# A change to a kernel

A Trainium2 kernel in Tile. Each change is traced through the code before it is run; then its result is given, and at the end why.

## The inputs

From the reference program:

~~~python
D_MODEL = 1024
BATCH = 1
SEQ = 512
DEPTH = 1
MEM_LEN = 256
MLA_HEADS = 8
QK_NOPE = 64
QK_ROPE = 32
V_HEAD = 64
Q_LORA = 256
KV_LORA = 256
ROPE_THETA = 10000.0
Q_BLOCK = 128
S5_GROUP_CH = 16
S5_WIDTH = 512
S5_GROUPS = S5_WIDTH // S5_GROUP_CH
S5_STATE = 64
DT_MIN = 1e-3
DT_MAX = 1e-1
XATTN_HEADS = 4
XATTN_HEAD_DIM = 128
N_EXPERTS = 64
TOP_K = 8
N_EXPERT_GROUPS = 8
TOPK_GROUPS = 4
EXPERT_FF = 256
SHARED_FF = 256
ROUTED_SCALE = 2.5
MOE_BLOCK = 128
LN_EPS = 1e-5
RMS_EPS = 1e-6
DEEPNORM_ALPHA = (2.0 * DEPTH) ** 0.25
DEEPNORM_BETA = (8.0 * DEPTH) ** -0.25
IN_SIZES = (Q_LORA, KV_LORA, QK_ROPE, S5_WIDTH, D_MODEL, D_MODEL)
IN_WIDTH = sum(IN_SIZES)
IN_OFFSETS = tuple(int(v) for v in np.cumsum(IN_SIZES)[:-1])
kernel_name = "hybrid_mla_s5_gated_deepnorm_moe"
_first_inputs = setup_inputs
_narrow_inputs = setup_inputs
~~~

## The kernel

This version passes the check below. Parts that the changes do not touch are left out, as marked.

~~~python
import math
from contextlib import ExitStack
import numpy as np
import concourse.bass as bass
from concourse import mybir
from concourse._compat import with_exitstack
from concourse.masks import make_identity
F32 = mybir.dt.float32
F32R = mybir.dt.float32r
F16 = mybir.dt.float16
BF16 = mybir.dt.bfloat16
I32 = mybir.dt.int32
AF = mybir.ActivationFunctionType
OP = mybir.AluOpType
# ... lines 15 to 17 left out
P = 128
T = 512
NT = T // P
D = 1024
KD = D // P
MEM = 256
NMT = MEM // P
# ... lines 25 to 31 left out
GI = 16
STEP = 4
CHUNKS = T // STEP
XH = 4
NE = 64
NG = 8
# ... lines 38 to 41 left out
RMS_EPS = 1e-6
# ... lines 43 to 45 left out
O_Q = 0
O_KV = 256
O_KR = 512
O_U = 544
# ... lines 50 to 62 left out
def layer(ctx, tc, x, mem, positions, w_in, q_norm_g, kv_norm_g, w_uq, w_ukv, w_mla_o,
# ... lines 64 to 67 left out
    V, S, G, PE = nc.vector, nc.scalar, nc.gpsimd, nc.tensor
    def dump(name, ap):
        if DBG is not None and name in DBG:
            nc.sync.dma_start(DBG[name], ap.bitcast(F32) if ap.dtype == F32R else ap)
    const = ctx.enter_context(tc.tile_pool(name="const", bufs=1))
    ring = ctx.enter_context(tc.tile_pool(name="ring", bufs=1))
    keep = ctx.enter_context(tc.tile_pool(name="keep", bufs=1))
    psum = ctx.enter_context(tc.tile_pool(name="psum", bufs=1, space=PSUM))
    dram = ctx.enter_context(tc.tile_pool(name="scratch", bufs=1, space=DRAM))
    def acc(name):
        return psum.tile([P, 512], F32, tag="acc", bufs=4, name=name)
    def aux(name):
        return psum.tile([P, 512], F32, tag="aux", bufs=2, name=name)
    def trp(name):
        return psum.tile([P, 512], F32, tag="tr", bufs=2, name=name)
    def load(src, name, shape, place=None):
        pool, tag, bufs = place or (ring, "wraw", 2)
        t = pool.tile([P, 2048], F32, tag=tag, bufs=bufs, name=name)
        a, b = shape
# ... lines 87 to 103 stand in the diff
    def project(units, outs, lhs, rhs):
        n = sum(z[0].shape[1] for z in units)
        k0 = 0
        for u in units:
            kn = u[0].shape[1]
            for i, o in enumerate(outs):
                for k in range(kn):
                    lh, ll = lhs(i, k0 + k, u[0][:, k], u[1][:, k])
                    rh, rl = rhs(i, k0 + k, u[0][:, k], u[1][:, k])
                    mm3(o, lh, ll, rh, rl, k0 + k == 0, k0 + k == n - 1)
            k0 += kn
    def cols_of(m):
        return slice(m * P, (m + 1) * P)
    def by_weight(i, k, h, l):
        return h[:, cols_of(i)], l[:, cols_of(i)]
    def whole(i, k, h, l):
        return h, l
    def mm3(o, lh, ll, rh, rl, start, stop):
        PE.matmul(o, lh, rh, start=start, stop=False)
        PE.matmul(o, lh, rl, start=False, stop=False)
        PE.matmul(o, ll, rh, start=False, stop=stop)
    def rsqrt(name, v, eps):
        n = v.shape[1]
        w = const.tile([P, 4, 4], F32, tag="rsq", bufs=4, name=name)
        ve, y, t = w[:, 0, :n], w[:, 1, :n], w[:, 2, :n]
        yi = w[:, 3, :n]
        V.tensor_scalar(ve, v, float(eps), None, OP.add)
        V.tensor_single_scalar(yi.bitcast(I32), ve.bitcast(I32), 1, OP.arith_shift_right)
        V.tensor_scalar(y.bitcast(I32), yi.bitcast(I32), -1.0, float(0x5F3759DF), OP.mult, OP.add)
        for _ in range(3):
            if n == 1:
                V.scalar_tensor_tensor(t, y, ve, y, OP.mult, OP.mult)
            else:
                V.tensor_tensor(t, y, y, OP.mult)
                V.tensor_tensor(t, t, ve, OP.mult)
            V.tensor_scalar(t, t, -0.5, 1.5, OP.mult, OP.add)
            V.tensor_tensor(y, y, t, OP.mult)
        return y
    ident = const.tile([P, P], F32, name="ident")
# ... lines 143 to 147 left out
    G.affine_select(out=causal, in_=causal, compare_op=OP.is_ge, fill=-BIG, base=0,
                    pattern=[[-1, P]], channel_multiplier=1)
# ... lines 150 to 156 left out
    xh = keep.tile([P, KD, T], F32R, tag="big", bufs=2, name="xh")
    xl = keep.tile([P, KD, T], F32R, tag="big", bufs=2, name="xl")
# ... lines 159 to 166 left out
    rows = const.tile([52, P], F32, name="rows")
    r0 = 0
    COL = {}
    for nm, a in (("q", q_norm_g), ("kv", kv_norm_g), ("l1g", ln1_g), ("l1b", ln1_b), ("mg", mem_ln_g),
                  ("mb", mem_ln_b), ("l2g", ln2_g), ("l2b", ln2_b)):
        n = a.shape[1] // P
# ... lines 173 to 175 left out
    tp = trp("rowst")
    PE.transpose(tp[:, :52], rows[:52, :], ident[:52, :52])
    cols = const.tile([P, 52], F32, name="cols")
    V.tensor_copy(cols, tp[:, :52])
    def col(nm, k):
        return cols[:, COL[nm] + k:COL[nm] + k + 1]
# ... lines 182 to 190 stand in the diff
    inv_row = const.tile([1, P], F32, name="inv_row")
    G.memset(inv_row, 0.0)
    inv = np.float32(10000.0) ** (-np.arange(0, ROPE, 2, dtype=np.float32) / np.float32(ROPE))
    for i in range(ROPE // 2):
        G.memset(inv_row[:, 64 + i:P:16], float(inv[i]))
    G.tensor_scalar(inv_row[:, 96:112], inv_row[:, 96:112], -1.0, None, OP.mult)
    trn_row = const.tile([1, P], F32, name="trn_row")
    G.memset(trn_row, 0.0)
    G.memset(trn_row[:, 64:96], 0.25)
    rc = const.tile([P, 2], F32, name="rope_cols")
    tp = trp("ropec")
    PE.transpose(tp[:, 0:1], inv_row, ident[:1, :1])
    PE.transpose(tp[:, 1:2], trn_row, ident[:1, :1])
    V.tensor_copy(rc, tp[:, 0:2])
    def reduce_angle(ang, k, turn):
        V.tensor_scalar(k, ang, 1.0 / TWO_PI, turn, OP.mult, OP.add)
        V.tensor_scalar(k, k, MAGIC, None, OP.add)
        V.tensor_scalar(k, k, MAGIC, None, OP.subtract)
# ... lines 209 to 216 stand in the diff
    V.tensor_scalar(ang[h64], ang[h64], rc[h64, 0:1], None, OP.mult)
    rk = posi.bitcast(F32)
    reduce_angle(ang[h64], rk[h64], rc[h64, 1:2])
    ph = const.tile([P, 1], F32, name="phase")
    V.tensor_scalar(ph, rc[:, 1:2], TWO_PI, None, OP.mult)
    V.tensor_scalar(ang[h64], ang[h64], ph[h64], PI_MAX, OP.add, OP.min)
    V.tensor_scalar(ang[h64], ang[h64], -PI_MAX, None, OP.max)
    S.activation(cs[h64], ang[h64], AF.Sin)
# ... lines 225 to 230 stand in the diff
    ldt = s5.tile([GI, 2], F32, name="ldt")
    G.dma_start(ldt, s5_log_dt[0].rearrange("(a b) -> a b", b=2))
    V.tensor_copy(nat[:, 2, :].rearrange("p (a b) -> p a b", a=2), ldt.unsqueeze(2).to_broadcast([GI, 2, 64]))
    tp = trp("s5p")
    PE.transpose(tp[:, 0:GI], nat[:, 0, :], ident[:GI, :GI])
    PE.transpose(tp[:, GI:2 * GI], nat[:, 1, :], ident[:GI, :GI])
    PE.transpose(tp[:, 2 * GI:3 * GI], nat[:, 2, :], ident[:GI, :GI])
    sp = s5.tile([P, 16, GI], F32, name="sp")
# ... lines 239 to 241 left out
    V.tensor_copy(sp[:, 0:3, :], tp[:, 0:3 * GI].rearrange("p (a b) -> p a b", a=3))
# ... lines 243 to 301 left out
    NI = 8
# ... lines 303 to 325 left out
    for c, src in ((0, s5_c_re), (1, s5_c_im)):
# ... lines 327 to 330 left out
        tp = trp(f"cstT{c}")
        for n in range(4):
            PE.transpose(tp[:, n * P:(n + 1) * P], cn[:, n].rearrange("p a b -> p (a b)"), ident)
        tv = tp.rearrange("p (a b h) -> p a b h", b=2, h=16)
# ... lines 335 to 366 left out
    for Q in range(4):
# ... lines 368 to 377 left out
        pkc = aux(f"pkc{Q}")
# ... lines 379 to 383 left out
        ks = s5.tile([P, QG, 16], F32, tag="ks", bufs=2, name=f"ks{Q}")
        V.tensor_copy(ks, kc)
        for b in range(2):
            r = slice(b * 64, b * 64 + 32)
            dv = dsb.rearrange("p (a b h) -> p a b h", b=2, h=16)[r, qs, b, :]
            t = tmp3[r, :QG * 16].rearrange("p (a b) -> p a b", a=QG)
            V.tensor_tensor(t, dv, dmask[r].unsqueeze(1).to_broadcast([32, QG, 16]), OP.mult)
            V.tensor_tensor(ks[r], ks[r], t, OP.add)
        for b in range(2):
# ... lines 393 to 404 stand in the diff
        for k in range(4):
            gi = 4 * n + k
            PE.transpose(tp[:, k * P:(k + 1) * P], ujs[:, 2 * gi:2 * gi + 2].rearrange("p a b c -> p (a b c)"), ident)
        (S.copy if n % 2 else V.tensor_copy)(U[:, 4 * n:4 * n + 4].rearrange("p a i j -> p a j i"),
                                             tp.rearrange("p (a j i) -> p a j i", a=4, i=NI))
    ys = s5.tile([P, STEP, 2 * GI, 16], F32, tag="uy", name="ys")
    for hf in range(2):
        gs = slice(hf * HG, (hf + 1) * HG)
        vv = s5.tile([P, 2, HG, NI + 1, NJ], F32, tag="vv", name=f"vv{hf}")
        V.memset(vv[:, :, :, 0, :], 0.0)
        for qu in range(2):
            Q = 2 * hf + qu
            for c in range(2):
                pv = aux(f"pv{Q}{c}")
# ... lines 419 to 454 left out
        for qu in range(2):
            Q = 2 * hf + qu
            w = factors(Q, 1, cst, -1, f"om{Q}")
            om = ims[Q].rearrange("p c g (b s h) -> p c g b s h", b=2, h=16)
            for b, r in enumerate(halves):
                for c in range(2):
                    (S.copy if b else G.tensor_copy)(om[r, c, :, b], w[r, c])
            py = aux(f"py{Q}")
            for k in range(QG):
                o = py[:, k * P:(k + 1) * P]
                PE.matmul(o, U[:, Q * QG + k].rearrange("p i j -> p (i j)"), tzs[Q][:, :, :, k, :], start=True, stop=False)
                for c in range(2):
                    PE.matmul(o, vv[:, c, qu * QG + k, 0:NI, :].rearrange("p i j -> p (i j)"),
                              ims[Q][:, c, k, :], start=False, stop=(c == 1))
# ... lines 469 to 496 stand in the diff
    for a, b in ((96, 80), (112, 64), (32, 16), (48, 0)):
        V.tensor_copy(krw[:, :, a:a + 16], krw[:, :, b:b + 16].bitcast(F32))
    pk = aux("pk")
    for k in range(KD):
# ... lines 501 to 507 stand in the diff
    S.copy(kr2[64:96], kr[96:128])
    S.copy(kr2[96:128], kr[64:96])
    V.tensor_tensor(kr[h64], kr[h64], kr2[h64], OP.add)
    dump("kr", kr[h64])
    def gates():
        sg = []
        for i, c0 in enumerate((O_GA, O_GA + 512, O_GB, O_GB + 512)):
            wg = w_cols(c0, f"wg{i}")
            pg = [acc(f"pg{i}{m}") for m in range(4)]
            project(wg, pg, by_weight, lambda m, k, h, l: (xh[:, k, :], xl[:, k, :]))
            for m in range(4):
                g = c2(f"sg{i}{m}")
                S.activation(g, pg[m], AF.Sigmoid)
                sg.append(g)
        return sg
    sg = gates()
    yT = keep.tile([P, 2, 4, T], F32R, tag="big", bufs=2, name="yT")
    for n in range(4):
        tp = trp(f"yT{n}")
        for s in range(STEP):
            PE.transpose(tp[:, s * P:(s + 1) * P], ys[:, s, 8 * n:8 * n + 8, :].rearrange("p g h -> p (g h)"), ident)
        for s in range(STEP):
            src = tp[:, s * P:(s + 1) * P].rearrange("p (i j) -> p i j", i=NI)
            h, l = (yT[:, z, n, :].rearrange("p (j i s) -> p s i j", i=NI, s=STEP)[:, s] for z in range(2))
            split(h, l, src)
    s5k.close()
    dump("yT", yT)
    at_stack = ExitStack()
    att = at_stack.enter_context(tc.tile_pool(name="att", bufs=1))
# ... lines 537 to 542 stand in the diff
        split(uh[:, k, :, 0:96], ul[:, k, :, 0:96], wr[:, k])
        for z in (uh, ul):
            G.tensor_copy(z[:, k, :, 96:112], z[:, k, :, 80:96].bitcast(F32))
            G.tensor_copy(z[:, k, :, 112:128], z[:, k, :, 64:80].bitcast(F32))
    wr = load(w_ukv[0].rearrange("(k p) n -> p k n", p=P), "wukv", (2, 1024)).rearrange("p k (h z c) -> p k h z c", h=HEADS, z=2)
    kvh, kvl = (z.rearrange("p (v k) (h c) -> p v k h c", v=2, h=HEADS) for z in hilo("wukv", (4, 512)))
    for v in range(2):
        for k in range(2):
            split(kvh[:, v, k], kvl[:, v, k], wr[:, k, :, v, :])
    vt = att.tile([P, NT, HEADS * VH], F32, name="vt")
    for t in range(NT):
        pv = acc(f"pvv{t}")
        for k in range(2):
            a, b = (z[:, 1, k].rearrange("p h c -> p (h c)") for z in (kvh, kvl))
            mm3(pv, cT[:, 0, 2 + k, t * P:(t + 1) * P], cT[:, 1, 2 + k, t * P:(t + 1) * P], a, b, k == 0, k == 1)
# ... lines 558 to 583 left out
        S.activation(pr, ps, AF.Exp, bias=st[:, 1:2], scale=scale, accum_out=st[:, 2:3])
        V.reciprocal(st[:, 3:4], st[:, 2:3])
        V.tensor_scalar(pr, pr, st[:, 3:4], None, OP.mult)
    aT = keep.tile([P, 2, 4, T], F32R, tag="big", bufs=2, name="aT")
    heads(0)
    for hp in range(HEADS // 2):
        if hp + 1 < HEADS // 2:
            heads(hp + 1)
        po = aux(f"po{hp}")
        for j in range(2):
            h = 2 * hp + j
            pt = att.tile([P, NT, NT, P], F32, tag="pt", bufs=2, name=f"pt{h}")
            for qb in range(NT):
                n = (qb + 1) * P
                ps = acc(f"ps{h}{qb}")
                PE.matmul(ps[:, :n], qT[h][:, qb * P:(qb + 1) * P], kT[h][:, :n], start=True, stop=False)
                PE.matmul(ps[:, n - P:n], identb, causal, start=False, stop=True)
                pr = att.tile([P, T], F32, tag="pr", bufs=2, name=f"pr{h}{qb}")
                softmax(att, f"sm{h}{qb}", ps[:, :n], n, 96.0 ** -0.5, pr[:, :n])
                tp = trp(f"prT{h}{qb}")
                for kb in range(qb + 1):
                    PE.transpose(tp[:, kb * P:(kb + 1) * P], pr[:, kb * P:(kb + 1) * P], ident)
                (S.copy if qb % 2 else V.tensor_copy)(pt[:, qb, 0:qb + 1, :],
                                                      tp[:, :n].rearrange("p (a b) -> p a b", b=P))
            for kb in range(NT):
                PE.matmul(po[j * 64:j * 64 + 64, kb * P:], vt[:, kb, h * VH:(h + 1) * VH], pt[:, kb:, kb, :],
# ... lines 610 to 620 stand in the diff
        G.dma_start(a, x[0, t * P:(t + 1) * P, :])
        xr.append(a)
    def residual(w_list, kn, lh, ll, name, scale):
        for nh in range(2):
            w = w_list(nh)
            pr = [acc(f"{name}{nh}{t}") for t in range(NT)]
            project(w, pr, lambda t, k, h, l: (lh(k, t), ll(k, t)), whole)
            for t in range(NT):
                V.scalar_tensor_tensor(xr[t][:, nh * 512:(nh + 1) * 512], xr[t][:, nh * 512:(nh + 1) * 512], scale, pr[t],
                                       OP.mult, OP.add)
    def normalize(a, name):
        st = const.tile([P, 2, 6], F32, tag="bn", bufs=4, name=name + "s")
        mv = const.tile([P, 2], F32, tag="mv", bufs=4, name=name + "m")
# ... lines 634 to 638 left out
    def transposed(a, name, g, b, h, l, pool):
        for q in range(2):
            tp = trp(f"{name}T{q}")
            tf = pool.tile([P, 4, P], F32, tag="tf", bufs=2, name=f"{name}f{q}")
            for k in range(4):
                kk = 4 * q + k
                PE.transpose(tp[:, k * P:(k + 1) * P], a[:, kk * P:(kk + 1) * P], ident)
            for k in range(4):
                kk = 4 * q + k
                S.activation(tf[:, k, :], tp[:, k * P:(k + 1) * P], AF.Identity, scale=col(g, kk), bias=col(b, kk))
            V.tensor_copy(h[:, 4 * q:4 * q + 4, :], tf)
            V.tensor_tensor(l[:, 4 * q:4 * q + 4, :], tf, h[:, 4 * q:4 * q + 4, :].bitcast(F32), OP.subtract)
    def affine_rows(g, b, scale, name, pool):
        o = []
        for i, src in enumerate((g, b)):
            t = pool.tile([P, D], F32, tag="gb", bufs=2, name=f"{name}{i}")
            nc.sync.dma_start(t, src[0:1, :].to_broadcast([P, D]))
            if scale != 1.0:
# ... lines 657 to 700 stand in the diff
    for t in range(NT):
        normalize(xr[t], f"ln1_{t}")
        transposed(xr[t], f"x1_{t}", "l1g", "l1b", x1h[:, :, t * P:(t + 1) * P], x1l[:, :, t * P:(t + 1) * P], post)
        G.tensor_tensor(xr[t], xr[t], ga, OP.mult)
        G.tensor_tensor(xr[t], xr[t], ba, OP.add)
    dump("x1h", x1h)
    dump("x1l", x1l)
# ... lines 708 to 714 stand in the diff
    project(w, [z[:, :MEM] for z in pk], by_weight, lambda m, k, h, l: (mmT[:, 0, k, :], mmT[:, 1, k, :]))
    for m in range(XH):
        S.copy(kx[:, m, :], pk[m][:, :MEM])
    w = w_half(w_kv, 512, "wxv")
    pv = [acc(f"pxv{t}") for t in range(NMT)]
    project(w, pv, lambda t, k, h, l: (mmT[:, 0, k, cols_of(t)], mmT[:, 1, k, cols_of(t)]), whole)
    for t in range(NMT):
        S.copy(vx[:, t, :], pv[t])
    w_q = w_xq[0].rearrange("(k p) n -> p k n", p=P)
    w = w_half(w_q, 0, "wxq")
    qx = []
# ... lines 726 to 735 stand in the diff
            tp = trp(f"pxT{m}{tt}")
            ps = acc(f"pxs{m}{tt}")
            for j in range(2):
                t = 2 * tt + j
                PE.matmul(ps[:, j * MEM:(j + 1) * MEM], qx[m][:, t * P:(t + 1) * P], kx[:, m, :], start=True, stop=True)
            for j in range(2):
                t = 2 * tt + j
                pr = post.tile([P, MEM], F32, tag="prx", bufs=2, name=f"prx{m}{t}")
                softmax(post, f"smx{m}{t}", ps[:, j * MEM:(j + 1) * MEM], MEM, 128.0 ** -0.5, pr)
                for b in range(NMT):
                    PE.transpose(tp[:, (2 * b + j) * P:(2 * b + j + 1) * P], pr[:, b * P:(b + 1) * P], ident)
            (S.copy if tt else V.tensor_copy)(pt[:, :, 2 * tt * P:(2 * tt + 2) * P],
                                              tp.rearrange("p (b j) -> p b j", b=NMT))
# ... lines 749 to 758 stand in the diff
        for nh in range(2):
            po = acc(f"pxr{t}{nh}")
            for k in range(XH):
# ... lines 762 to 767 stand in the diff
    ga, ba = affine_rows(ln2_g, ln2_b, 1.0, "ln2", post)
    for t in range(NT):
        normalize(xr[t], f"ln2_{t}")
        transposed(xr[t], f"x2_{t}", "l2g", "l2b", x2h[:, :, t * P:(t + 1) * P], x2l[:, :, t * P:(t + 1) * P], post)
        G.tensor_tensor(xr[t], xr[t], ga, OP.mult)
        G.tensor_tensor(xr[t], xr[t], ba, OP.add)
# ... lines 774 to 797 stand in the diff
                    channel_multiplier=0)
    tri = rt.tile([P, P], BF16, name="tri")
    G.memset(tri, 0.0)
    G.affine_select(out=tri, in_=tri, compare_op=OP.is_ge, fill=1.0, base=0, pattern=[[-1, P]], channel_multiplier=1)
    ones = rt.tile([P, P], BF16, name="ones")
    G.memset(ones, 1.0)
    bias = rt.tile([P, NE], F32, name="bias")
# ... lines 805 to 822 stand in the diff
    V.tensor_tensor(sel, sc, bias.unsqueeze(1).to_broadcast([P, NT, NE]), OP.add)
    dump("sel", sel)
    sg8 = sel.rearrange("p t (g c) -> p (t g) c", c=8)
    two = rt.tile([P, NT * NG, 28], F32, name="two")
    o = 0
    for d in range(1, 8):
        V.tensor_tensor(two[:, :, o:o + 8 - d], sg8[:, :, 0:8 - d], sg8[:, :, d:8], OP.add)
# ... lines 830 to 844 stand in the diff
    gm = r4("gm", NG)
    V.tensor_scalar(gm, grk, 3.5, None, OP.is_lt)
    gneg = r4("gneg", NG)
    V.tensor_scalar(gneg, gm, -1.0, BIG, OP.add, OP.mult)
    gmb = gm.rearrange("p t g -> p (t g)").unsqueeze(2).to_broadcast([P, NT * NG, 8])
    gnb = gneg.rearrange("p t g -> p (t g)").unsqueeze(2).to_broadcast([P, NT * NG, 8])
# ... lines 851 to 877 left out
    V.tensor_tensor(wgt, wgt, wsum.unsqueeze(2).to_broadcast([P, NT, NE]), OP.mult)
    for i in range(3):
        V.tensor_copy(vals[:, :, :, 2 + i], wgt)
        if i < 2:
            V.tensor_tensor(wgt, wgt, vals[:, :, :, 2 + i], OP.subtract)
            V.tensor_scalar(wgt, wgt, 2048.0, None, OP.mult)
    posm = r4("posm")
    V.scalar_tensor_tensor(posm, pp[:, :NT * NE].rearrange("p (t e) -> p t e", t=NT), 1.0, msk, OP.add, OP.mult)
    posh = moe.tile([P, NT, NE], F16, name="posh")
    V.tensor_scalar(posh, posm, -1.0, None, OP.add)
    cmax = rt.tile([P, 1], F32, name="cmax")
    V.tensor_reduce(cmax, pc[:, :NE], AX.X, OP.max)
    over = moe.tile([P, 1], I32, name="over")
# ... lines 891 to 897 stand in the diff
        oh_ = moe.tile([P, NT, P], F16, tag="onehot", bufs=2, name=name)
        V.tensor_tensor(oh_, iota.unsqueeze(1).to_broadcast([P, NT, P]), posn.to_broadcast([P, NT, P]), OP.is_equal)
        return oh_
    def place_of(pi_, j, e):
        oh_ = onehot(None, posh[:, :, e:e + 1], f"oneh{e}")
        for t in range(NT):
            PE.matmul(pi_[:, 5 * j:5 * j + 5], oh_[:, t, :], vals[:, t, e, :], start=(t == 0), stop=(t == NT - 1))
    def placed(pi_, n, io, wo, name):
        pv = pi_[:, 0:5 * n].rearrange("p (e c) -> p e c", c=5)
        f = moe.tile([P, 8, 5], F32, tag="fi", bufs=2, name=name)[:, :n]
        V.tensor_copy(f, pv)
        V.scalar_tensor_tensor(io, f[:, :, 0], float(T), f[:, :, 1], OP.add, OP.add)
        V.scalar_tensor_tensor(wo, f[:, :, 4], 1.0 / 2048, f[:, :, 3], OP.mult, OP.add)
        V.scalar_tensor_tensor(wo, wo, 1.0 / 2048, f[:, :, 2], OP.mult, OP.add)
    BATCH = 8
    pi_ = aux("pidx0")
# ... lines 914 to 930 stand in the diff
    def halves_of(e, z):
        h, l = hilo(f"eg{e}{z}", (4, 512))
        for j in range(2):
            split(h[:, 2 * j:2 * j + 2], l[:, 2 * j:2 * j + 2], raw[e][0][:, 4 * z + 2 * j:4 * z + 2 * j + 2])
        wsp[e, z] = h, l
    def turn(e):
        xg = xgs[e % 3]
        h, l = (moe.tile([P, KD, P], F32R, tag=f"xg{z}", bufs=2, name=f"xg{z}{e}") for z in "hl")
        for z in range(2):
            tp = trp(f"xgT{e}{z}")
            for k in range(4):
                PE.transpose(tp[:, k * P:(k + 1) * P], xg[:, 4 * z + k::KD], ident)
            split(h[:, 4 * z:4 * z + 4, :], l[:, 4 * z:4 * z + 4, :], tp.rearrange("p (a b) -> p a b", a=4))
        xgt[e] = h, l
# ... lines 945 to 956 left out
    def turned(h, name):
        tp = trp(f"hT{name}")
        for k in range(2):
            PE.transpose(tp[:, k * P:(k + 1) * P], h[:, k::2], ident)
        hT_ = moe.tile([P, 2, P], F32, tag="hT", bufs=2, name=f"hT{name}")
        S.copy(hT_, tp[:, 0:2 * P].rearrange("p (a b) -> p a b", a=2))
        return hT_
    def down(hT_, wd, w, ix, name):
        y = moe.tile([P, D], F32, tag="y", bufs=3, name=f"y{name}")
        for nh in range(2):
            po = acc(f"pd{name}{nh}")
            for k in range(2):
                PE.matmul(po, hT_[:, k, :], wd[:, k, nh * 512:(nh + 1) * 512], start=(k == 0), stop=(k == 1))
            o = y[:, nh * 512:(nh + 1) * 512]
            if nh:
                S.activation(o, po, AF.Copy, scale=w)
            else:
                V.tensor_scalar(o, po, w, None, OP.mult)
# ... lines 975 to 995 stand in the diff
            for k in range(2):
                mm3(po, hh[:, k, t * P:(t + 1) * P], hl[:, k, t * P:(t + 1) * P], wd[0][:, k, nh * 512:(nh + 1) * 512],
                    wd[1][:, k, nh * 512:(nh + 1) * 512], k == 0, k == 1)
            o = xr[t][:, nh * 512:(nh + 1) * 512]
            V.scalar_tensor_tensor(o, o, ALPHA, po, OP.mult, OP.add)
        G.dma_start(yd[t * P:(t + 1) * P, :], xr[t])
    halves_of(0, 0)
# ... lines 1003 to 1010 stand in the diff
            hts[e - 1] = turned(hs.pop(e - 1), e - 1)
        gate_up(e, 1)
        hs[e] = gated(pgus.pop(e), e)
        if e + 1 < NE:
            halves_of(e + 1, 0)
            turn(e + 1)
        if e:
            down(hts.pop(e - 1), raw.pop(e - 1)[1], ws[:, e - 1:e], idx[:, e - 1:e], e - 1)
        if e + 1 < NE:
            halves_of(e + 1, 1)
        b0, j = e - e % BATCH + BATCH, e % BATCH
        if b0 < NE and j < BATCH // 2:
            if j == 0:
                pi_ = aux(f"pidx{e}")
# ... lines 1025 to 1030 left out
    with tc.For_i(0, n_over, 1) as e:
# ... lines 1032 to 1034 left out
        V.tensor_copy(vcol, vals[:, :, bass.ds(e, 1), :].rearrange("p t o c -> p t (o c)"))
        w_gu = w_exp_gu[0, bass.ds(e, 1)].rearrange("o (p k) n -> p (o k) n", k=KD)
        w_d = w_exp_down[0, bass.ds(e, 1)].rearrange("o (p k) n -> p (o k) n", k=2)
        gu = [load(w_gu[:, 4 * z:4 * z + 4, :], f"og{z}", (4, 512)) for z in range(2)]
        wd = load(w_d, "od", (2, 1024), (ering, "en", 1))
        for b in range(1, NT):
            pb_ = moe.tile([P, NT, 1], F16, tag="pcb", bufs=1, name=f"pcb{b}")
            V.tensor_scalar(pb_[:, :, 0], pcol, float(-P * b), None, OP.add)
            oh_ = onehot(None, pb_, f"oneo{b}")
            po = trp(f"oidx{b}")
            for t in range(NT):
                PE.matmul(po[:, 0:5], oh_[:, t, :], vcol[:, t, :], start=(t == 0), stop=(t == NT - 1))
            ix = moe.tile([P, 1], I32, tag="ixo", bufs=1, name=f"ixo{b}")
# ... lines 1048 to 1054 stand in the diff
                    PE.transpose(tp[:, k * P:(k + 1) * P], xgs[0][:, 4 * z + k::KD], ident)
                S.copy(xgo[:, 4 * z:4 * z + 4, :], tp.rearrange("p (a b) -> p a b", a=4))
            pgu = acc(f"pguo{b}")
# ... lines 1058 to 1064 stand in the diff
        G.tensor_tensor(xr[t], xr[t], ga, OP.mult)
        G.tensor_tensor(xr[t], xr[t], ba, OP.add)
        nc.sync.dma_start(out[0, t * P:(t + 1) * P, :], xr[t])
_INS = ["x", "mem", "positions", "w_in", "q_norm_g", "kv_norm_g", "w_uq", "w_ukv", "w_mla_o", "s5_a_re", "s5_a_im",
        "s5_log_dt", "s5_b_re", "s5_b_im", "s5_c_re", "s5_c_im", "s5_d", "w_s5_glu", "w_out", "ln1_g", "ln1_b",
        "mem_ln_g", "mem_ln_b", "w_xq", "w_xkv", "w_xo", "ln2_g", "ln2_b", "w_router", "router_bias", "w_exp_gu",
        "w_exp_down", "w_sh_gu", "w_sh_down", "ln3_g", "ln3_b"]
def kernel(**inputs):
# ... lines 1073 to 1077 left out
    for name in _INS:
        a = np.ascontiguousarray(inputs[name])
        arrays[f"in_{name}_dram"] = a
        args.append(nc.dram_tensor(f"in_{name}_dram", a.shape, mybir.dt.from_np(a.dtype), kind="ExternalInput").ap())
    args.append(nc.dram_tensor("out_0_dram", (1, T, D), F32, kind="ExternalOutput").ap())
# ... lines 1083 to 1086 left out
~~~

## The check

Each version is built for the chip and then run in the instruction-level simulator with its race detector on. The run must end, and the outputs must be finite and agree with the reference within bounds. A version can fail by a data race, a semaphore race, a deadlock, NaN or inf, wrong values, a read of memory that it has not written, or a refusal by the build. The simulator fills memory that was never written with NaN and refuses most reads of bytes that still belong to an earlier tile. Tile gives a tile its slot at its first write; tiles of one tag take their slots in the order in which the code first writes them, while other ready work may be reordered; a deadlock over slots is found when the kernel is built.

## Change 1, to the kernel above

~~~diff
--- before.py
+++ after.py
@@ -87,17 +87,18 @@
         v = t[:, :a * b].rearrange("p (a b) -> p a b", a=a)
         nc.sync.dma_start(v, src)
         return v
-    def hilo(name, shape, bufs=2):
+    def hilo(name, shape, place=None):
         a, b = shape
-        h = ring.tile([P, 2048], F32R, tag="whi", bufs=bufs, name=name + "h")
-        l = ring.tile([P, 2048], F32R, tag="wlo", bufs=bufs, name=name + "l")
+        pool, bufs = place or (ring, 2)
+        h = pool.tile([P, 2048], F32R, tag="whi", bufs=bufs, name=name + "h")
+        l = pool.tile([P, 2048], F32R, tag="wlo", bufs=bufs, name=name + "l")
         return tuple(z[:, :a * b].rearrange("p (a b) -> p a b", a=a) for z in (h, l))
     def split(h, l, src):
         S.copy(h, src)
         V.tensor_tensor(l, src, h.bitcast(F32), OP.subtract)
-    def weight(src, name, shape):
+    def weight(src, name, shape, place=None):
         r = load(src, name + "r", shape)
-        h, l = hilo(name, shape)
+        h, l = hilo(name, shape, place)
         with tc.high_priority(offset=AHEAD):
             split(h, l, r)
         return h, l
@@ -182,9 +183,9 @@
     w_inv = w_in[0].rearrange("(k p) n -> p k n", p=P)
     def w_cols(c0, name):
         return [weight(w_inv[:, 4 * q:4 * q + 4, c0:c0 + 512], f"{name}{q}", (4, 512)) for q in range(2)]
-    c2_stack = ExitStack()
-    c2p = c2_stack.enter_context(tc.tile_pool(name="c2p", bufs=1))
-    cq_stack = ExitStack()
+    c2_stack, cf_stack, cq_stack = ExitStack(), ExitStack(), ExitStack()
+    c2p = c2_stack.enter_context(tc.tile_pool(name="c2p", bufs=1, side="right"))
+    cfp = cf_stack.enter_context(tc.tile_pool(name="cfp", bufs=1, side="right"))
     mla = cq_stack.enter_context(tc.tile_pool(name="mla", bufs=1))
     def c2(name, dt=F32):
         return c2p.tile([P, T], dt, tag="c2", bufs=17, name=name)
@@ -209,8 +210,8 @@
         for c in (PI_A, PI_B, PI_C):
             V.scalar_tensor_tensor(ang, k, -c, ang, OP.mult, OP.add)
     cs = mla.tile([P, T], F32, name="cs")
-    posi = mla.tile([P, T], I32, tag="m2", bufs=3, name="posi")
-    ang = mla.tile([P, T], F32, tag="m2", bufs=3, name="ang")
+    posi = cfp.tile([P, T], I32, tag="m2", bufs=3, name="posi")
+    ang = cfp.tile([P, T], F32, tag="m2", bufs=3, name="ang")
     h64 = slice(64, 128)
     nc.sync.dma_start(posi[h64], positions[0:1, :].to_broadcast([64, T]))
     V.tensor_copy(ang[h64], posi[h64])
@@ -225,6 +226,34 @@
     dump("cs", cs[h64])
     s5k = ExitStack()
     s5 = s5k.enter_context(tc.tile_pool(name="s5", bufs=1))
+    ujs = s5.tile([P, 2 * GI, STEP, 16], F32, tag="uy", name="ujs")
+    wu = w_cols(O_U, "wu")
+    pu = [acc(f"pu{s}") for s in range(STEP)]
+    project(wu, pu, lambda i, k, h, l: (xh[:, k, i::STEP], xl[:, k, i::STEP]), whole)
+    for s in range(STEP):
+        S.copy(ujs[:, :, STEP - 1 - s, :], pu[s].rearrange("p (g h) -> p g h", h=16))
+    cf = cfp.tile([P, 4, T], F32, name="cf")
+    wq = w_cols(O_Q, "wqkv")
+    ssq = const.tile([P, NT, 2], F32, name="ssq")
+    pls = [acc(f"pl{t}") for t in range(NT)]
+    project(wq, pls, lambda i, k, h, l: (xh[:, k, cols_of(i)], xl[:, k, cols_of(i)]), whole)
+    for t in range(NT):
+        pl = pls[t]
+        c = cfp.tile([P, 512], F32, tag="m2", bufs=3, name=f"lat{t}")
+        for j in range(2):
+            S.activation(c[:, j * 256:(j + 1) * 256], pl[:, j * 256:(j + 1) * 256], AF.Square,
+                         accum_out=ssq[:, t, j:j + 1])
+        ms = const.tile([P, 2], F32, tag="ms", bufs=2, name=f"ms{t}")
+        V.tensor_scalar(ms, ssq[:, t, :], 1.0 / 256, None, OP.mult)
+        rs = rsqrt(f"rms{t}", ms, RMS_EPS)
+        for j in range(2):
+            S.activation(c[:, j * 256:(j + 1) * 256], pl[:, j * 256:(j + 1) * 256], AF.Copy, scale=rs[:, j:j + 1])
+        tp = trp(f"cT{t}")
+        for k in range(4):
+            PE.transpose(tp[:, k * P:(k + 1) * P], c[:, k * P:(k + 1) * P], ident)
+        for k in range(4):
+            g = col("q", k) if k < 2 else col("kv", k - 2)
+            S.activation(cf[:, k, cols_of(t)], tp[:, cols_of(k)], AF.Copy, scale=g)
     nat = s5.tile([P, 4, P], F32, tag="fac", name="nat")[:GI]
     G.dma_start(nat[:, 0, :], s5_a_re[0].rearrange("(a b) p -> a (b p)", b=2))
     G.dma_start(nat[:, 1, :], s5_a_im[0].rearrange("(a b) p -> a (b p)", b=2))
@@ -393,12 +422,6 @@
             for s_ in range(STEP):
                 sh = (STEP - 1 - s_) * 16
                 nc.sync.dma_start(tzs[Q][b * 64 + sh:b * 64 + 64, b, s_], ks[b * 64:b * 64 + 64 - sh])
-    ujs = s5.tile([P, 2 * GI, STEP, 16], F32, tag="uy", name="ujs")
-    wu = w_cols(O_U, "wu")
-    pu = [acc(f"pu{s}") for s in range(STEP)]
-    project(wu, pu, lambda i, k, h, l: (xh[:, k, i::STEP], xl[:, k, i::STEP]), whole)
-    for s in range(STEP):
-        S.copy(ujs[:, :, STEP - 1 - s, :], pu[s].rearrange("p (g h) -> p g h", h=16))
     U = s5.tile([P, GI, NI, NJ], F32, name="U")
     for n in range(4):
         tp = trp(f"uT{n}")
@@ -469,28 +492,6 @@
             g0 = 2 * Q * QG
             S.activation(ys[:, :, g0:g0 + 8, :].rearrange("p s g h -> p g s h"),
                          py.rearrange("p (g s h) -> p g s h", s=STEP, h=16), AF.Gelu_apprx_tanh)
-    cf = mla.tile([P, 4, T], F32, name="cf")
-    wq = w_cols(O_Q, "wqkv")
-    ssq = const.tile([P, NT, 2], F32, name="ssq")
-    pls = [acc(f"pl{t}") for t in range(NT)]
-    project(wq, pls, lambda i, k, h, l: (xh[:, k, cols_of(i)], xl[:, k, cols_of(i)]), whole)
-    for t in range(NT):
-        pl = pls[t]
-        c = mla.tile([P, 512], F32, tag="m2", bufs=3, name=f"lat{t}")
-        for j in range(2):
-            S.activation(c[:, j * 256:(j + 1) * 256], pl[:, j * 256:(j + 1) * 256], AF.Square,
-                         accum_out=ssq[:, t, j:j + 1])
-        ms = const.tile([P, 2], F32, tag="ms", bufs=2, name=f"ms{t}")
-        V.tensor_scalar(ms, ssq[:, t, :], 1.0 / 256, None, OP.mult)
-        rs = rsqrt(f"rms{t}", ms, RMS_EPS)
-        for j in range(2):
-            S.activation(c[:, j * 256:(j + 1) * 256], pl[:, j * 256:(j + 1) * 256], AF.Copy, scale=rs[:, j:j + 1])
-        tp = trp(f"cT{t}")
-        for k in range(4):
-            PE.transpose(tp[:, k * P:(k + 1) * P], c[:, k * P:(k + 1) * P], ident)
-        for k in range(4):
-            g = col("q", k) if k < 2 else col("kv", k - 2)
-            S.activation(cf[:, k, cols_of(t)], tp[:, cols_of(k)], AF.Copy, scale=g)
     krr = load(w_inv[:, :, O_KR:O_KR + ROPE], "krr", (KD, ROPE))
     krw = ring.tile([P, 2048], F32R, tag="whi", bufs=2, name="krw")[:, :KD * P].rearrange("p (a b) -> p a b", a=KD)
     split(krw[:, :, 64:96], krw[:, :, 0:32], krr)
@@ -501,7 +502,7 @@
         PE.matmul(pk, krw[:, k, :], xh[:, k, :], start=(k == 0), stop=False)
         PE.matmul(pk, krw[:, k, :], xl[:, k, :], start=False, stop=(k == KD - 1))
     kr = mla.tile([P, T], F32, name="kr")
-    kr2 = mla.tile([P, T], F32, tag="m2", bufs=3, name="kr2")
+    kr2 = cfp.tile([P, T], F32, tag="m2", bufs=3, name="kr2")
     S.copy(kr[h64], pk[0:64])
     V.tensor_tensor(kr[h64], pk[h64], kr[h64], OP.add)
     V.tensor_tensor(kr[h64], kr[h64], cs[h64], OP.mult)
@@ -537,6 +538,9 @@
     cT = att.tile([P, 2, 4, T], F32R, name="cT")
     for j in range(2):
         split(cT[:, 0, 2 * j:2 * j + 2], cT[:, 1, 2 * j:2 * j + 2], cf[:, 2 * j:2 * j + 2])
+    cf_stack.close()
+    r2_stack = ExitStack()
+    r2 = r2_stack.enter_context(tc.tile_pool(name="ring2", bufs=1, side="right"))
     wr = load(w_uq[0].rearrange("(k p) n -> p k n", p=P), "wuq", (2, 768)).rearrange("p k (h c) -> p k h c", h=HEADS)
     uh, ul = (z.rearrange("p a (h c) -> p a h c", h=HEADS) for z in hilo("wuq", (2, 1024)))
     for k in range(2):
@@ -610,11 +614,30 @@
                           start=(kb == 0), stop=(kb == NT - 1))
         split(aT[:, 0, hp], aT[:, 1, hp], po)
     dump("aT", aT)
+    w_g = w_s5_glu[0].rearrange("(k p) n -> p k n", p=P)
+    for mg in range(2):
+        wg = weight(w_g[:, :, D + mg * 512:D + (mg + 1) * 512], f"wgg{mg}", (4, 512), (r2, 1))
+        for m in range(4):
+            M = 4 * mg + m
+            pg = aux(f"pgl{M}")
+            for k in range(4):
+                mm3(pg, wg[0][:, k, cols_of(m)], wg[1][:, k, cols_of(m)], yT[:, 0, k], yT[:, 1, k], k == 0, k == 3)
+            sgl = att.tile([P, T], F32, tag="sgl", bufs=2, name=f"sgl{M}")
+            S.activation(sgl, pg, AF.Sigmoid)
+            G.tensor_tensor(sg[8 + M], sg[8 + M], sgl, OP.mult)
+        wv = weight(w_g[:, :, mg * 512:(mg + 1) * 512], f"wgv{mg}", (4, 512), (r2, 1))
+        for m in range(4):
+            M = 4 * mg + m
+            pv = aux(f"pval{M}")
+            for k in range(4):
+                mm3(pv, wv[0][:, k, cols_of(m)], wv[1][:, k, cols_of(m)], yT[:, 0, k], yT[:, 1, k], k == 0, k == 3)
+            V.tensor_tensor(sg[8 + M], pv, sg[8 + M], OP.mult)
+    r2_stack.close()
     at_stack.close()
     cq_stack.close()
+    xrp = ctx.enter_context(tc.tile_pool(name="xrp", bufs=1))
     po_stack = ExitStack()
     post = po_stack.enter_context(tc.tile_pool(name="post", bufs=1))
-    xrp = ctx.enter_context(tc.tile_pool(name="xrp", bufs=1, side="right"))
     xr = []
     for t in range(NT):
         a = xrp.tile([P, D], F32, name=f"xr{t}")
@@ -657,44 +680,34 @@
                 G.tensor_scalar(t, t, scale, None, OP.mult)
             o.append(t)
         return o
-    mmT = post.tile([P, 2, KD, MEM], F32R, name="mmT")
+    mmT = post.tile([P, 2, KD, MEM], F32R, tag="mmT", name="mmT")
     for t in range(NMT):
-        a = post.tile([P, D], F32, tag="memt", bufs=1, name=f"mem{t}")
+        a = post.tile([P, D], F32, tag="gb", bufs=2, name=f"mem{t}")
         G.dma_start(a, mem[0, t * P:(t + 1) * P, :])
         normalize(a, f"lnm_{t}")
         transposed(a, f"mm_{t}", "mg", "mb", mmT[:, 0, :, t * P:(t + 1) * P], mmT[:, 1, :, t * P:(t + 1) * P], post)
     w_o = w_mla_o[0].rearrange("(k p) n -> p k n", p=P)
-    w_g = w_s5_glu[0].rearrange("(k p) n -> p k n", p=P)
-    mh, ml = [None] * KD, [None] * KD
+    mh, ml = [], []
     for mg in range(2):
         wa = weight(w_o[:, :, mg * 512:(mg + 1) * 512], f"wo{mg}", (4, 512))
-        wg = weight(w_g[:, :, D + mg * 512:D + (mg + 1) * 512], f"wgg{mg}", (4, 512))
-        pa = [acc(f"pa{mg}{m}") for m in range(4)]
-        project([wa], pa, by_weight, lambda m, k, h, l: (aT[:, 0, k], aT[:, 1, k]))
-        for m in range(4):
-            ga = sg[4 * mg + m]
-            V.tensor_tensor(ga, pa[m], ga, OP.mult)
-        pg = [acc(f"pgl{mg}{m}") for m in range(4)]
-        project([wg], pg, by_weight, lambda m, k, h, l: (yT[:, 0, k], yT[:, 1, k]))
-        for m in range(4):
-            gb = sg[8 + 4 * mg + m]
-            sgl = post.tile([P, T], F32, tag="sgl", bufs=2, name=f"sgl{mg}{m}")
-            S.activation(sgl, pg[m], AF.Sigmoid)
-            G.tensor_tensor(gb, gb, sgl, OP.mult)
-        wv = weight(w_g[:, :, mg * 512:(mg + 1) * 512], f"wgv{mg}", (4, 512))
-        pv = [acc(f"pval{mg}{m}") for m in range(4)]
-        project([wv], pv, by_weight, lambda m, k, h, l: (yT[:, 0, k], yT[:, 1, k]))
         for m in range(4):
             M = 4 * mg + m
-            ga, gb = sg[M], sg[8 + M]
-            V.tensor_tensor(gb, pv[m], gb, OP.mult)
-            V.tensor_tensor(ga, ga, gb, OP.add)
-            mh[M], ml[M] = c2(f"mh{M}", F32R), c2(f"ml{M}", F32R)
-            split(mh[M], ml[M], ga)
+            pa = acc(f"pa{M}")
+            for k in range(4):
+                mm3(pa, wa[0][:, k, cols_of(m)], wa[1][:, k, cols_of(m)], aT[:, 0, k], aT[:, 1, k], k == 0, k == 3)
+            ga = sg[M]
+            V.tensor_tensor(ga, pa, ga, OP.mult)
+            V.tensor_tensor(ga, ga, sg[8 + M], OP.add)
+            h, l = c2(f"mh{M}", F32R), c2(f"ml{M}", F32R)
+            split(h, l, ga)
+            mh.append(h)
+            ml.append(l)
     w_ov = w_out[0].rearrange("(k p) n -> p k n", p=P)
     residual(lambda nh: [weight(w_ov[:, 4 * q:4 * q + 4, nh * 512:(nh + 1) * 512], f"wout{nh}{q}", (4, 512))
                          for q in range(2)], KD,
              lambda k, t: mh[k][:, t * P:(t + 1) * P], lambda k, t: ml[k][:, t * P:(t + 1) * P], "pout", ALPHA)
+    c2_stack.close()
+    ering = ctx.enter_context(tc.tile_pool(name="ering", bufs=1, side="right"))
     x1h = keep.tile([P, KD, T], F32R, tag="big", bufs=2, name="x1h")
     x1l = keep.tile([P, KD, T], F32R, tag="big", bufs=2, name="x1l")
     ga, ba = affine_rows(ln1_g, ln1_b, ALPHA, "ln1", post)
@@ -708,7 +721,7 @@
     w_kv = w_xkv[0].rearrange("(k p) n -> p k n", p=P)
     def w_half(src, n0, name):
         return [weight(src[:, 4 * q:4 * q + 4, n0:n0 + 512], f"{name}{q}", (4, 512)) for q in range(2)]
-    kx = post.tile([P, XH, MEM], F32, name="kx")
+    kx = post.tile([P, XH, MEM], F32, tag="kx", name="kx")
     vx = post.tile([P, NMT, 512], F32, name="vx")
     w = w_half(w_kv, 0, "wxk")
     pk = [acc(f"pxk{m}") for m in range(XH)]
@@ -726,10 +739,11 @@
     pq = [acc(f"pxq{m}") for m in range(XH)]
     project(w, pq, by_weight, lambda m, k, h, l: (x1h[:, k, :], x1l[:, k, :]))
     for m in range(XH):
-        a = c2(f"qx{m}")
+        a = post.tile([P, T], F32, tag="qx", bufs=4, name=f"qx{m}")
         S.copy(a, pq[m])
         qx.append(a)
-    oh, ol = [], []
+    ohl = post.tile([P, 2, XH, T], F32R, tag="mmT", name="ohl")
+    oh, ol = ([ohl[:, z, m] for m in range(XH)] for z in range(2))
     for m in range(XH):
         pt = post.tile([P, NMT, T], F32, tag="ptx", bufs=2, name=f"ptx{m}")
         for tt in range(2):
@@ -749,10 +763,7 @@
         po = aux(f"pxo{m}")
         for b in range(NMT):
             PE.matmul(po, vx[:, b, m * P:(m + 1) * P], pt[:, b, :], start=(b == 0), stop=(b == NMT - 1))
-        a, b = c2(f"oh{m}", F32R), c2(f"ol{m}", F32R)
-        split(a, b, po)
-        oh.append(a)
-        ol.append(b)
+        split(oh[m], ol[m], po)
     w_x = w_xo[0].rearrange("(k p) n -> p k n", p=P)
     wx = [weight(w_x[:, :, nh * 512:(nh + 1) * 512], f"wxo{nh}", (4, 512)) for nh in range(2)]
     for t in range(NT):
@@ -762,6 +773,10 @@
                 mm3(po, oh[k][:, cols_of(t)], ol[k][:, cols_of(t)], wx[nh][0][:, k], wx[nh][1][:, k], k == 0, k == XH - 1)
             o = xr[t][:, nh * 512:(nh + 1) * 512]
             V.tensor_tensor(o, o, po, OP.add)
+    wrr = post.tile([P, KD, NE], F32, tag="tf", bufs=2, name="wrr")
+    G.dma_start(wrr, w_router[0].rearrange("(k p) e -> p k e", p=P))
+    wrt = post.tile([P, KD, P], F32R, tag="kx", name="wrt")
+    split(wrt[:, :, 0:NE], wrt[:, :, NE:2 * NE], wrr)
     x2h = keep.tile([P, KD, T], F32R, tag="big", bufs=2, name="x2h")
     x2l = keep.tile([P, KD, T], F32R, tag="big", bufs=2, name="x2l")
     x2d = dram.tile([T, D], F32, name="x2d")
@@ -774,24 +789,10 @@
         nc.sync.dma_start(x2d[t * P:(t + 1) * P, :], xr[t])
     dump("x2h", x2h)
     dump("x2l", x2l)
-    po_stack.close()
-    c2_stack.close()
-    moe = ctx.enter_context(tc.tile_pool(name="moe", bufs=1))
     sel_stack = ExitStack()
     rt = sel_stack.enter_context(tc.tile_pool(name="rt", bufs=1, side="right"))
     def r4(name, n=NE, dt=F32):
         return rt.tile([P, NT, n], dt, name=name)
-    xgs = []
-    for i in range(3):
-        a = moe.tile([P, D], F32, name=f"xg{i}")
-        G.memset(a, 0.0)
-        xgs.append(a)
-    iota = moe.tile([P, P], F16, name="iota")
-    G.iota(iota, [[1, P]], base=0, channel_multiplier=0, allow_small_or_imprecise_dtypes=True)
-    vals = moe.tile([P, NT, NE, 5], F16, name="vals")
-    G.iota(vals[:, :, :, 0], [[0, NT], [0, NE]], base=0, channel_multiplier=1, allow_small_or_imprecise_dtypes=True)
-    for t in range(NT):
-        G.memset(vals[:, t, :, 1], float(P * t - T))
     low = rt.tile([P, NG, NG], F32, name="low")
     G.memset(low, 1.0)
     G.affine_select(out=low, in_=low, compare_op=OP.is_gt, fill=0.0, base=0, pattern=[[1, NG], [-1, NG]],
@@ -805,18 +806,28 @@
     G.dma_start(bias, router_bias[0:1, :].to_broadcast([P, NE]))
     ii = rt.tile([P, NE], F32, name="ii")
     V.tensor_tensor(ii, ident[:, 0:64], ident[:, 64:128], OP.add)
-    wrr = load(w_router[0].rearrange("(k p) e -> p k e", p=P), "wrr", (KD, NE))
-    wrt = ring.tile([P, 2048], F32R, tag="whi", bufs=2, name="wrt")[:, :KD * P].rearrange("p (a b) -> p a b", a=KD)
-    split(wrt[:, :, 0:NE], wrt[:, :, NE:2 * NE], wrr)
     ps = acc("plog")
     for k in range(KD):
         PE.matmul(ps, wrt[:, k, :], x2h[:, k, :], start=(k == 0), stop=False)
         PE.matmul(ps, wrt[:, k, :], x2l[:, k, :], start=False, stop=(k == KD - 1))
-    lg = rt.tile([P, T], F32, name="lg")
+    lg = post.tile([P, T], F32, tag="tf", bufs=2, name="lg")
     S.copy(lg, ps)
     ps = acc("plogT")
     for t in range(NT):
         PE.matmul(ps[:, t * NE:(t + 1) * NE], lg[:, t * P:(t + 1) * P], ii, start=True, stop=True)
+    po_stack.close()
+    moe = ctx.enter_context(tc.tile_pool(name="moe", bufs=1))
+    xgs = []
+    for i in range(3):
+        a = moe.tile([P, D], F32, name=f"xg{i}")
+        G.memset(a, 0.0)
+        xgs.append(a)
+    iota = moe.tile([P, P], F16, name="iota")
+    G.iota(iota, [[1, P]], base=0, channel_multiplier=0, allow_small_or_imprecise_dtypes=True)
+    vals = moe.tile([P, NT, NE, 5], F16, name="vals")
+    G.iota(vals[:, :, :, 0], [[0, NT], [0, NE]], base=0, channel_multiplier=1, allow_small_or_imprecise_dtypes=True)
+    for t in range(NT):
+        G.memset(vals[:, t, :, 1], float(P * t - T))
     sc = r4("sc")
     S.activation(sc, ps[:, :NT * NE].rearrange("p (t e) -> p t e", t=NT), AF.Sigmoid)
     sel = r4("sel")
@@ -830,15 +841,13 @@
         o += 8 - d
     gsc = r4("gsc", NG)
     V.tensor_reduce(gsc.rearrange("p t g -> p (t g)"), two, AX.X, OP.max)
-    before = rt.tile([P, NT * NG, NG], F32, name="before")
-    tie = rt.tile([P, NT * NG, NG], F32, name="tie")
+    before, tie = two[:, :, 0:NG], two[:, :, NG:2 * NG]
     for t in range(NT):
         oth = gsc[:, t:t + 1, :].to_broadcast([P, NG, NG])
         own = gsc[:, t, :].unsqueeze(2).to_broadcast([P, NG, NG])
         V.tensor_tensor(before[:, t * NG:(t + 1) * NG], oth, own, OP.is_gt)
         V.tensor_tensor(tie[:, t * NG:(t + 1) * NG], oth, own, OP.is_equal)
-    tv = tie.rearrange("p (t a) b -> p t a b", t=NT)
-    V.tensor_tensor(tv, tv, low.unsqueeze(1).to_broadcast([P, NT, NG, NG]), OP.mult)
+        V.tensor_tensor(tie[:, t * NG:(t + 1) * NG], tie[:, t * NG:(t + 1) * NG], low, OP.mult)
     V.tensor_tensor(before, before, tie, OP.add)
     grk = r4("grk", NG)
     V.tensor_reduce(grk.rearrange("p t g -> p (t g)"), before, AX.X, OP.add)
@@ -891,7 +900,21 @@
     V.tensor_scalar(over, cmax, P + 0.5, float(NE), OP.is_gt, OP.mult)
     n_over = nc.values_load(over[0:1, 0:1], min_val=0, max_val=NE)
     sel_stack.close()
-    ering = ctx.enter_context(tc.tile_pool(name="ering", bufs=1, side="right"))
+    wsg = w_half(w_sh_gu[0].rearrange("(k p) n -> p k n", p=P), 0, "wsgu")
+    wdr = load(w_sh_down[0].rearrange("(k p) n -> p k n", p=P), "wsdr", (2, 1024))
+    wide = [(ering, "ew", 2)] * 2 + [(keep, "big", 2)] * 2
+    narrow = [(ering, "en", 1)] + [(ring, "wraw", 2)] * 2
+    raw, wsp, xgt, hts, pgus, scat = {}, {}, {}, {}, {}, []
+    def fetch(e):
+        pool, tag, bufs = wide[e % 4]
+        g = pool.tile([P, KD, 512], F32R if tag == "big" else F32, tag=tag, bufs=bufs, name=f"eg{e}")
+        g = g.bitcast(F32) if tag == "big" else g
+        w_gu = w_exp_gu[0, e].rearrange("(p k) n -> p k n", k=KD)
+        for z in range(2):
+            nc.sync.dma_start(g[:, 4 * z:4 * z + 4], w_gu[:, 4 * z:4 * z + 4, :])
+        raw[e] = g, load(w_exp_down[0, e].rearrange("(p k) n -> p k n", k=2), f"ed{e}", (2, 1024), narrow[e % 3])
+    for e in range(3):
+        fetch(e)
     idx = moe.tile([P, NE], I32, name="idx")
     ws = moe.tile([P, NE], F32, name="ws")
     def onehot(o, posn, name):
@@ -914,17 +937,6 @@
     for e in range(BATCH):
         place_of(pi_, e, e)
     placed(pi_, BATCH, idx[:, 0:BATCH], ws[:, 0:BATCH], "fi0")
-    wide = [(keep, "big", 2)] * 2 + [(ering, "ew", 1)]
-    narrow = [(ring, "wraw", 2)] * 2 + [(ering, "en", 1)]
-    raw, wsp, xgt, hts, pgus, scat = {}, {}, {}, {}, {}, []
-    def fetch(e):
-        pool, tag, bufs = wide[(e + 2) % 3]
-        g = pool.tile([P, KD, 512], F32R if tag == "big" else F32, tag=tag, bufs=bufs, name=f"eg{e}")
-        g = g.bitcast(F32) if tag == "big" else g
-        w_gu = w_exp_gu[0, e].rearrange("(p k) n -> p k n", k=KD)
-        for z in range(2):
-            nc.sync.dma_start(g[:, 4 * z:4 * z + 4], w_gu[:, 4 * z:4 * z + 4, :])
-        raw[e] = g, load(w_exp_down[0, e].rearrange("(p k) n -> p k n", k=2), f"ed{e}", (2, 1024), narrow[(e + 2) % 3])
     def gather(xg, ix):
         G.indirect_dma_start(out=xg, out_offset=None, in_=x2d[:, :],
                              in_offset=bass.IndirectOffsetOnAxis(ap=ix, axis=0), bounds_check=T - 1, oob_is_err=False)
@@ -975,21 +987,21 @@
         G.indirect_dma_start(out=yd[:, :], out_offset=bass.IndirectOffsetOnAxis(ap=ix, axis=0),
                              in_=y, in_offset=None, bounds_check=T - 1, oob_is_err=False, compute_op=OP.add)
     hs = {}
-    for e in range(2):
-        fetch(e)
+    for e in range(3):
         gather(xgs[e], idx[:, e:e + 1])
     yd = dram.tile([T, D], F32, name="yd")
-    w_s = w_sh_gu[0].rearrange("(k p) n -> p k n", p=P)
-    w = w_half(w_s, 0, "wsgu")
-    hT = moe.tile([P, 2, T], F32, name="shT")
+    hT = moe.tile([P, 2, T], F32, tag="y", bufs=3, name="shT")
     pg = [acc(f"psg{m}") for m in range(4)]
-    project(w, pg, by_weight, lambda m, k, h, l: (x2h[:, k, :], x2l[:, k, :]))
+    for z in range(2):
+        zs = slice(z * 256, (z + 1) * 256)
+        project(wsg, [a[:, zs] for a in pg], by_weight, lambda m, k, h, l: (x2h[:, k, zs], x2l[:, k, zs]))
     for m in range(2):
         S.activation(hT[:, m, :], pg[m], AF.Silu)
         V.tensor_tensor(hT[:, m, :], pg[2 + m], hT[:, m, :], OP.mult)
-    hh, hl = (moe.tile([P, 2, T], F32R, name=f"sh{z}") for z in "hl")
+    hh, hl = hilo("sh", (2, T))
     split(hh, hl, hT)
-    wd = weight(w_sh_down[0].rearrange("(k p) n -> p k n", p=P), "wsd", (2, 1024))
+    wd = hilo("wsd", (2, 1024))
+    split(*wd, wdr)
     for t in range(NT):
         for nh in range(2):
             po = acc(f"psd{t}{nh}")
@@ -1003,8 +1015,9 @@
     turn(0)
     halves_of(0, 1)
     for e in range(NE):
-        if e + 2 < NE:
-            fetch(e + 2)
+        if e + 3 < NE:
+            fetch(e + 3)
+        if 0 < e < NE - 2:
             gather(xgs[(e + 2) % 3], idx[:, e + 2:e + 3])
         gate_up(e, 0)
         if e:
@@ -1048,7 +1061,7 @@
             wo = moe.tile([P, 1], F32, tag="wso", bufs=1, name=f"wso{b}")
             placed(po, 1, ix, wo, f"fo{b}")
             gather(xgs[0], ix)
-            xgo = moe.tile([P, KD, P], F32, tag="xgo", bufs=1, name=f"xgo{b}")
+            xgo = moe.tile([P, KD, P], F32, tag="y", bufs=3, name=f"xgo{b}")
             for z in range(2):
                 tp = trp(f"xgo{b}{z}")
                 for k in range(4):
@@ -1058,7 +1071,9 @@
             for k in range(KD):
                 PE.matmul(pgu, xgo[:, k, :], gu[k // 4][:, k % 4, :], start=(k == 0), stop=(k == KD - 1))
             down(turned(gated(pgu, f"o{b}"), f"o{b}"), wd, wo, ix, f"o{b}")
-    ga, ba = affine_rows(ln3_g, ln3_b, 1.0, "ln3", moe)
+    ga, ba = xgs[0:2]
+    G.dma_start(ga, ln3_g[0:1, :].to_broadcast([P, D]))
+    G.dma_start(ba, ln3_b[0:1, :].to_broadcast([P, D]))
     for t in range(NT):
         nc.sync.dma_start(xr[t], yd[t * P:(t + 1) * P, :])
         normalize(xr[t], f"ln3_{t}")
~~~

### Trace

1. The hunks in order.
- `hilo`/`weight`: optional `(pool, bufs)` pair, tags whi/wlo.
- Pools: `c2p` and the new `cfp` on the right; `mla` keeps `cs` and `kr`.
- posi, ang, lat and kr2 (tag m2, 3 slots) and `cf` move to `cfp`.
- The u-projection and the latent block move ahead of S5 setup.
- `cf_stack.close()`, then `r2` opens on the right.
- The GLU moves after attention: `aux` banks, `att` tag sgl, one-slot weights in `r2`.
- `xrp` goes left, under `post`. `mmT`/`ohl` share a tag, as do `kx`/`wrt`, mem/gb, and wrr/lg/tf.
- `c2_stack` closes after the output residual; `ering` opens there with ew at 2 slots.
- Router work moves before `po_stack.close()`; `before`/`tie` become views of `two`.
- Fetch depth 3, `wide[e % 4]`, `narrow[e % 3]`; three gathers before the loop.
- Shared expert split into two column halves; shT and xgo take tag y; ln3 rows land in `xgs[0:2]`.

2. Do the pools close in stack order? Right: c2p, cfp; cfp closes; r2 opens and closes; c2p closes; ering opens; rt opens and closes. Left: mla, s5 (closed by `s5k.close()`), att, then `at_stack.close()` and `cq_stack.close()`, then xrp, post (closed), moe. Every close removes the top of its side.

3. Is a cfp tile used after the close? `kr2` is last read by `V.tensor_tensor(kr[h64], kr[h64], kr2[h64], OP.add)`, and `cf` by the splits into `cT`; both stand before `cf_stack.close()`. m2 order is posi, ang, lat0 to lat3, kr2; lat1 takes a slot released by an earlier tile, and `rk = posi.bitcast(F32)` ends with `reduce_angle`. No overlap in use.

4. Do the early projections have their inputs? `xh`/`xl`, `ident`, `cols` and `col`, `rsqrt` and `w_cols` all stand above the new position. `pu` takes four acc slots, freed by four `S.copy`; `pls` takes the next four. `ujs` holds tag uy until the `uT` transposes, and `ys` comes after those in code. Any uy tile on an unseen S5 line cannot be judged.

5. GLU in r2 with one slot: is there a circular wait? wgg0 needs an empty slot. Its matmuls for m=0..3 use `aux` (2 slots), freed by `S.activation(sgl, pg, AF.Sigmoid)`; sgl is freed by the G multiply. wgv0's split waits for wgg0's last matmul, which waits on nothing from wgv0. Even at raised priority, that split cannot receive its slot before the release. wgg1 then waits on wgv0 in the same way. Loads rotate through wraw and are freed by the splits. The chain runs forward only.

6. Values of the GLU: gate columns `D + mg*512`, value columns `mg*512`; `sg[8+M]` is multiplied by sgl, then by pv. Later `ga = pa*ga + sg[8+M]`. The product is the one the removed lines formed. Engines: G touches `sg` and `sgl` only, both SBUF; V takes one PSUM input.

7. c2 has 17 slots: sg fills 16 and mh0 is the 17th. Can ml0 get a slot, given that its write reads sg0? `V.tensor_tensor(ga, ga, sg[8 + M], OP.add)` is the last read of sg8, so sg8's slot is free. Then mh1 takes sg0's and ml1 takes sg9's; at M=7, mh7 takes sg6's and ml7 takes sg15's. qx, oh and ol no longer draw on c2, so closing it after `residual` is sound.

8. Shared tags in post. `ohl`: 2·4·512·4 = 16384 bytes, equal to mmT at 2·8·256·4; mmT's last read is the vx projection, earlier in code. `wrt`: 8·128·4 = 4096, as kx; kx's last read is the `pxs` matmul, ahead of the split. `wrr` is 2048 bytes in tf and is released by that split before the x2 tiles cycle; `lg` follows them and is read by the `plogT` matmuls before `po_stack.close()`. `sc` then reads PSUM, which stays open.

9. `before`/`tie` over `two`: gsc is reduced from `two` before either is written. `before` uses columns 0:8 and `tie` 8:16 of 28, disjoint. `low` is [P,8,8], matching each `tie` slice. Numerically unchanged.

10. The shared expert's two starts in one bank: z=0 accumulates columns 0:256 of each pg, then z=1 starts on 256:512. The Trainium skill's PSUM page says a `first_mm` clears the bank's bits but not its data. In queue order z=0 has run k=0..7 of all three products before z=1's start, so no later z=0 matmul adds. Could z=1's unit 0 slip ahead of z=0's unit 1? Two TensorE accesses to one bank of one tile are held in queue order, so both halves keep their sums.

11. Fetches ahead of the shared expert. eg0 and eg1 use ew; eg2 asks for a big slot while x2h and x2l are still to be read. Their release follows `project(wsg, ...)`. Does that project wait on eg2? It needs wsg, whose loads precede the fetches, and x2h/x2l. It does not. wraw order: wsgu0, wsgu1, wdr, ed1, ed2; ed2 waits for `split(*wd, wdr)`, which waits for whi: wsgu0, wsgu1, sh, wsd. All of that clears without eg2 or ed2.

12. Loop trips. e=0: fetch(3) gives eg3 x2h's slot; ed3 (tag en) waits for `down(0)`, issued at e=1, and nothing before it reads ed3. e=1: eg4 takes ew from eg0, whose halves were split before the loop; gather(3) overwrites xgs[0] after turn(0). e=30: eg33 takes ew from eg29. e=60: fetch(63). e=61: gather(63); e=62 and 63 do neither. Experts 0,1,2 are gathered beforehand, after `placed` fills idx 0:8. Every expert appears once.

13. Tag y: shT, y and xgo are each 4096 bytes. The ln3 rows overwrite xgs after the overflow loop, the last user of xgs[0], and are written over all 128 partitions.

14. Space. The post/rt overlap is 48 + 32 + 40 + 16 + 54 = 190 KiB plus const, rt and small statistics tiles; printed rt tiles come to about 8.3 KiB, and parts of rt and const are left out. During attention the change adds about 6 KiB (r2 16 for 14, sgl 4), with att partly left out. Neither total can be formed, so this stays open.

15. Weighing: no printed line shows a fault. The riskiest new access is eg2's DMA into x2l's slot, ordered before the shared expert's reads in code; it is closed by slot assignment at first write after release, with a project that needs nothing from it. A refusal for space is the residual risk, ahead of a slot cycle. The forecast is a pass.

Verdict before the run: it passes the check (chance of passing: 75 in 100).

### Result

The version passed the check.

## Why change 1 passed

A near version deadlocked:

~~~text
DeadlockException: Deadlock detected!
Tile ed3_4955 (needed by I-4956, InstDMACopy from kernel.py::88) is waiting for a slot of tag 'en' of pool 'ering' (bufs=1); all of that tag's slots are held by ed0_4555.
Tile eg4_5026 (needed by I-5027, InstDMACopy from kernel.py::912) is waiting for a slot of tag 'ew' of pool 'ering' (bufs=2); all of that tag's slots are held by eg0_4552, eg1_4557.
Tile wsgu0r_4633 (needed by I-4634, InstDMACopy from kernel.py::88) is waiting for a slot of tag 'wraw' of pool 'ring' (bufs=2); all of that tag's slots are held by ed1_4560, ed2_4565.
[cut]
~~~

From that version to this one:

~~~diff
--- before.py
+++ after.py
@@ -901,4 +901,6 @@
     n_over = nc.values_load(over[0:1, 0:1], min_val=0, max_val=NE)
     sel_stack.close()
+    wsg = w_half(w_sh_gu[0].rearrange("(k p) n -> p k n", p=P), 0, "wsgu")
+    wdr = load(w_sh_down[0].rearrange("(k p) n -> p k n", p=P), "wsdr", (2, 1024))
     wide = [(ering, "ew", 2)] * 2 + [(keep, "big", 2)] * 2
     narrow = [(ering, "en", 1)] + [(ring, "wraw", 2)] * 2
@@ -989,11 +991,9 @@
         gather(xgs[e], idx[:, e:e + 1])
     yd = dram.tile([T, D], F32, name="yd")
-    w_s = w_sh_gu[0].rearrange("(k p) n -> p k n", p=P)
-    w = w_half(w_s, 0, "wsgu")
     hT = moe.tile([P, 2, T], F32, tag="y", bufs=3, name="shT")
     pg = [acc(f"psg{m}") for m in range(4)]
     for z in range(2):
         zs = slice(z * 256, (z + 1) * 256)
-        project(w, [a[:, zs] for a in pg], by_weight, lambda m, k, h, l: (x2h[:, k, zs], x2l[:, k, zs]))
+        project(wsg, [a[:, zs] for a in pg], by_weight, lambda m, k, h, l: (x2h[:, k, zs], x2l[:, k, zs]))
     for m in range(2):
         S.activation(hT[:, m, :], pg[m], AF.Silu)
@@ -1001,5 +1001,6 @@
     hh, hl = hilo("sh", (2, T))
     split(hh, hl, hT)
-    wd = weight(w_sh_down[0].rearrange("(k p) n -> p k n", p=P), "wsd", (2, 1024))
+    wd = hilo("wsd", (2, 1024))
+    split(*wd, wdr)
     for t in range(NT):
         for nh in range(2):
~~~

The easiest place to break was tag `wraw`, which has two slots. `narrow` sends `ed1` and `ed2` there, and each is read only by its expert's `down` inside the loop. In the near version `fetch` stood before `w_half(w_s, 0, "wsgu")`. The message shows `wsgu0r` waiting for `wraw`, held by `ed1` and `ed2`.

The printed code closes the circle. `down(1)` needs `halves_of` tiles in `whi`/`wlo`, and those come after `wsgu`, `sh` and `wsd` in the same tags, so the shared expert had to go first. `ed3` waiting on `ed0` and `eg4` on `eg0`, `eg1` likely follow from that.

Here `wsg = w_half(...)` and `wdr = load(...)` precede the fetches. The `wraw` order is `wsgu0`, `wsgu1`, `wdr`, `ed1`, `ed2`. The first two are freed by their splits and the third by `split(*wd, wdr)`, none of which needs an expert weight. `eg2`, in a `big` slot, needs only `x2h` or `x2l` released by the shared expert.

The rule is the statement given with the check that tiles of one tag are first written in code order; the message shows the slot holders.

On a chip. No chip run of this version is shown, and a pass in the simulator leaves that open.

The trace in hindsight. Step 11 decided it: it walks the `wraw` order and shows that `split(*wd, wdr)` needs neither `eg2` nor `ed2`. Step 15 ranks `eg2`'s DMA into `x2l`'s slot as the riskiest access, while the near version's run broke on `wraw`; step 11 had covered both. The recounted sums hold: 190 KiB in step 14, 16384 and 4096 bytes in step 8, the 17 slots in step 7, and the trips in step 12. The result settles step 14's open space question and, in the simulator, step 10's reliance on queue order between the two column halves. Step 4 left uy users on unseen S5 lines open, and step 14 rested on partly left-out const, rt and att tiles.

To carry over. When prefetches that are freed only inside a later loop share a slot tag with work that must finish before that loop, list the tag's first writes in code order and check that, whenever all of the tag's slots are held, a holder is freed without the waiting tile or the later ones.
